# A change to a kernel

A Trainium2 kernel in Tile for eight cores. Each change is traced through the code before it is run; then its result is given, and at the end why.

## The inputs

From the reference program:

~~~python
D_MODEL = 1024
BATCH = 1
SEQ = 1024
DEPTH = 2
CTX_LEN = 256
GRID_W = 64
Q_BLOCK = 128
ROPE_BASE = 10000.0
EPS = 1e-6
GQA_HEADS = 8
GQA_KV_HEADS = 2
GQA_HEAD_DIM = 64
MLA_HEADS = 8
MLA_Q_RANK = 256
MLA_KV_RANK = 128
MLA_NOPE_DIM = 64
MLA_ROPE_DIM = 32
MLA_V_DIM = 64
ATTN_WIDTH = GQA_HEADS * GQA_HEAD_DIM + MLA_HEADS * MLA_V_DIM
ATTN_SPLITS = (GQA_HEADS * GQA_HEAD_DIM, GQA_KV_HEADS * GQA_HEAD_DIM, GQA_KV_HEADS * GQA_HEAD_DIM,
               MLA_Q_RANK, MLA_KV_RANK, MLA_ROPE_DIM, ATTN_WIDTH)
ATTN_IN = (GQA_HEADS + 2 * GQA_KV_HEADS) * GQA_HEAD_DIM + MLA_Q_RANK + MLA_KV_RANK + MLA_ROPE_DIM + ATTN_WIDTH
HY_WIDTH = D_MODEL
HY_ORDER = 2
HY_SHORT = 3
HY_BANDS = 16
HY_EMB = 1 + 2 * HY_BANDS
HY_FFN = 64
HY_FAST_DECAY = 0.3
HY_SLOW_DECAY = 1.5
HY_DECAY_TARGET = 1e-2
kernel_name = "hybrid_gqa_mla_hyena_prefix_dit"
~~~

The reference program's inputs, by name, type and shape, before any split over the cores:

~~~text
x: bfloat16 [1, 1024, 1024]
c: bfloat16 [1, 1024]
ctx: bfloat16 [1, 256, 1024]
c_ctx: bfloat16 [1024]
ada_w: bfloat16 [2, 1024, 3072]
ada_b: bfloat16 [2, 3072]
norm_w: bfloat16 [2, 1024]
attn_w_in: bfloat16 [1, 1024, 2208]
attn_q_norm: bfloat16 [1, 64]
attn_k_norm: bfloat16 [1, 64]
mla_q_norm: bfloat16 [1, 256]
mla_kv_norm: bfloat16 [1, 128]
mla_w_uq: bfloat16 [1, 256, 768]
mla_w_ukv: bfloat16 [1, 128, 1024]
attn_w_out: bfloat16 [1, 1024, 1024]
hy_w_in: bfloat16 [1, 1024, 4096]
hy_conv_w: bfloat16 [1, 3, 3072]
hy_conv_b: bfloat16 [1, 3072]
hy_ffn_w1: bfloat16 [1, 33, 64]
hy_ffn_b1: bfloat16 [1, 64]
hy_ffn_w2: bfloat16 [1, 64, 64]
hy_ffn_b2: bfloat16 [1, 64]
hy_ffn_w3: bfloat16 [1, 64, 4096]
hy_ffn_b3: bfloat16 [1, 4096]
hy_freq: bfloat16 [1, 64]
hy_skip: bfloat16 [1, 2, 1024]
hy_w_out: bfloat16 [1, 1024, 1024]
final_norm_w: bfloat16 [1024]
~~~

## The kernel

This version passes the check below. Parts that the changes do not touch are left out, as marked.

~~~python
import contextlib
import math
import ml_dtypes
import numpy as np
import concourse.bass as bass
import concourse.tile as tile
from concourse import mybir
dt = mybir.dt
AF = mybir.ActivationFunctionType
ALU = mybir.AluOpType
AX = mybir.AxisListType
F32, F16, BF16 = dt.float32, dt.float16, dt.bfloat16
GROUP = [list(range(8))]
EPS = 1e-6
DBG = None
def input_shard_spec():
    r = ("core_a", "core_b", "hbm")
    return {
        "x": (None, r, None),
        "ada_w": (None, None, r),
        "ada_b": (None, r),
        "mla_w_ukv": (None, None, r),
    }
def _tables():
    n = 1024
    f = np.concatenate([np.arange(0, 512, 2), np.arange(1, 512, 2)])
    w = 2.0 * np.pi * (f + 0.5) / n
    t = np.arange(512)
    ang = t[:, None] * w[None, :]
    tabs = np.stack([np.cos(ang), -np.sin(ang), np.cos(ang).T / 512.0, -np.sin(ang).T / 512.0])
    tabs = tabs.reshape(4, 4, 128, 512).transpose(0, 2, 1, 3)
    pos = np.arange(n)
    tt = np.linspace(0.0, 1.0, n, dtype=np.float32)
    wp = ((2.0 * math.pi / n) * pos.astype(np.float32))[:, None]
    bands = np.linspace(1e-4, 15, 16, dtype=np.float32)
    emb = np.concatenate([tt[:, None], np.cos(wp * bands), -np.sin(wp * bands)], axis=-1).T
    hi = emb.astype(np.float16)
    emb2 = np.concatenate([hi, (emb - hi.astype(np.float32)).astype(np.float16)], axis=0)
    deltas = np.linspace(math.log(1e-2) / 1.5, math.log(1e-2) / 0.3, 1024, dtype=np.float32)
    dec = np.exp(-tt[:, None].astype(np.float64) * np.abs(deltas)[None, :])
    dec = dec.reshape(8, 128, 8, 128).transpose(2, 1, 0, 3)
    rows = (pos // 64).astype(np.float32)
    cols = (pos % 64).astype(np.float32)
    def rope(rot):
        q = rot // 4
        inv = 10000.0 ** (-np.arange(q, dtype=np.float32) / q)
        ar, ac = rows[:, None] * inv, cols[:, None] * inv
        c = np.concatenate([np.cos(ar), np.cos(ar), np.cos(ac), np.cos(ac)], 1)
        s = np.concatenate([-np.sin(ar), np.sin(ar), -np.sin(ac), np.sin(ac)], 1)
        return c, s
    c64, s64 = rope(64)
    c32, s32 = rope(32)
    rp = np.concatenate([c64, s64, c32, s32], 1).reshape(8, 128, 192)
    h = lambda a: np.ascontiguousarray(a, dtype=np.float16)
    return h(tabs), h(emb2), h(dec), h(rp)
def kernel(tc: tile.TileContext, ins: dict, outs: list) -> None:
    with contextlib.ExitStack() as es:
        _body(tc, ins, outs, es)
def _body(tc, ins, outs, es):
    nc = tc.nc
    class InOrder:
        def __init__(self, eng):
            self._eng = eng
        def __getattr__(self, name):
            fn = getattr(self._eng, name)
            def call(*a, **k):
                r = fn(*a, **k)
                return tc.keep_in_program_order(r) if hasattr(r, "ins") else r
            return call
    V, S, G, PE, SP = (InOrder(e) for e in (nc.vector, nc.scalar, nc.gpsimd, nc.tensor, nc.sync))
    tabs, emb_np, dec_np, rope_np = _tables()
# ... lines 72 to 76 left out
    d_idb = nc.inline_tensor(np.eye(128, dtype=ml_dtypes.bfloat16), name="idb_tab")
    mem = es.enter_context(tc.sbuf_pool(name="mem", bufs=1))
    pB = es.enter_context(tc.psum_pool(name="pB", bufs=2))
    pS = es.enter_context(tc.psum_pool(name="pS", bufs=2))
    pA = es.enter_context(tc.psum_pool(name="pA", bufs=1))
    pF = es.enter_context(tc.psum_pool(name="pF", bufs=1))
    SIZE = {"P": 68 * 1024, "Y": 58 * 1024, "X": 62 * 1024}
    BASE = {"P": 0, "Y": SIZE["P"], "X": SIZE["P"] + SIZE["Y"]}
    top = {"P": 0, "Y": 0, "X": 0}
    peak = {"P": 0, "Y": 0, "X": 0}
    slots = {}
    def place(reg, shape, d):
        nb = mybir.dt.size(d)
        for n in shape[1:]:
            nb *= n
        o = top[reg]
        top[reg] += -(-nb // 32) * 32
        peak[reg] = max(peak[reg], top[reg])
        return BASE[reg] + o
    def TR_(reg):
        return lambda shape, d, name: mem.tile(shape, d, name=name, offset=place(reg, shape, d))
    T, TP, TY = TR_("X"), TR_("P"), TR_("Y")
    def W(shape, d, name, tag, bufs=2, reg="X"):
        if tag not in slots:
            slots[tag] = [0] + [place(reg, shape, d) for _ in range(bufs)]
        q = slots[tag]
        q[0] += 1
        return mem.tile(shape, d, name=name, offset=q[1 + (q[0] - 1) % bufs])
    def dbg(name, ap):
        if DBG is not None:
            DBG(nc, name, ap)
    cnt = [0]
    def ps(pool, tag, shape, d=F32):
        cnt[0] += 1
        return pool.tile(shape, d, name=f"ps{tag}{cnt[0]}", tag=tag)
    def bc(ap, dim, n):
        shp = list(ap.shape)
        shp.insert(dim, n)
        return ap.unsqueeze(dim).broadcast_to(shp)
    def opened(ap):
        n = ap.shape[1]
        return PE.matmul(ap, zrow[:, 0:128], zrow[:, 0:n], start=True, stop=False)
    triggers = []
    def gather(dst, src, pat="R p f -> S p R f", **kw):
        with tc.collective(replica_groups=GROUP, shared_outs=[dst], sems=1) as cc:
            (recv,) = cc.sems
            cc.remote_dma_broadcast_einops(dst, src, remote_sem=recv, **(kw or {"repeat": pat}))
            triggers.append(cc.last_trigger.ins.name)
            cc.wait_inc(recv, 16, acquire=[dst])
    def after_send(inst):
        tc.add_manual_dep(inst.ins, triggers[-1],
                          mybir.DependencyInfo(mybir.DependencyClass.Sync, mybir.DependencyReason.DATA))
        return inst
    def table(fn):
        if fn is not None:
            S.preload_act_table(fn)
        else:
            S.preload_act_table_set("natural_log_exp_and_others")
    pid = SP.partition_id()
    ada0 = T([128, 8, 384], BF16, "ada0")
    emb2 = T([66, 1024], F16, "emb2")
# ... lines 138 to 152 left out
    S.dma_start(out=idb[:], in_=d_idb[:, :])
    SP.dma_start(out=stc[0:8, :], in_=ins["c"][0].rearrange("(k p) -> k p", p=128))
    S.dma_start(out=stc[8:16, :], in_=ins["c_ctx"].rearrange("(k p) -> k p", p=128))
    SP.dma_start(out=ada0[:], in_=ins["ada_w"][0].rearrange("(k p) c -> p k c", p=128))
    S.dma_start(out=xr[:], in_=ins["x"][0])
    SP.dma_start(out=stg[16:22, :], in_=ins["ada_b"].rearrange("l (k p) -> (l k) p", p=128))
    S.dma_start(out=emb2[:], in_=d_emb[:, :])
    S.dma_start(out=id16[:], in_=d_id16[:, :])
    SP.dma_start(out=stg[0:16, :], in_=ins["norm_w"].rearrange("l (k p) -> (l k) p", p=128))
    SP.dma_start(out=W1a[:, 0:4, :], in_=w_in[:, 0:4, 512:1184])
# ... lines 163 to 169 left out
        SP.dma_start(out=w2s[64 * h:64 * h + 64, :], in_=ins["hy_ffn_w2"][0])
    S.dma_start(out=wqk[:, 0, :], in_=ins["attn_q_norm"][0:1, :].broadcast_to([128, 64]))
    S.dma_start(out=wqk[:, 1, :], in_=ins["attn_k_norm"][0:1, :].broadcast_to([128, 64]))
# ... lines 173 to 193 left out
    VM = TP([128, 10, 66], F16, "VM")
# ... lines 195 to 200 left out
    table(AF.Silu)
    p = ps(pS, "S", [128, 16], BF16)
    PE.transpose(p[:], stc[:], idb[0:16, 0:16])
    cols = TP([128, 38], F32, "cols")
    sT = TP([128, 2, 8], F16, "sT")
    S.activation(sT[:], p[:].rearrange("p (a k) -> p a k", a=2), AF.Silu)
    table(None)
    p = ps(pS, "S", [128, 22], BF16)
    PE.transpose(p[:], stg[:], idb[0:22, 0:22])
    V.tensor_copy(cols[:, 16:38], p[:])
    p = ps(pS, "S", [128, 3, 2])
    for j in range(3):
        for k in range(8):
# ... lines 214 to 216 left out
    MA0 = TP([128, 8, 3, 2], F32, "MA0")
    gather(MA0[:].rearrange("p r j a -> p r (j a)"), mod0[:].rearrange("p j a -> p (j a)"))
    m0 = MA0[:].rearrange("p r j a -> p (r j) a")
    a0 = TY([128, 8, 2], F32, "a0")
    after_send(SP.dma_start(out=W1a[:, 4:8, :], in_=w_in[:, 4:8, 512:1184]))
    rope = TY([128, 192], F16, "rope")
    SP.dma_start(out=rope[:], in_=d_rope[bass.ds(pid, 1), :, :].rearrange("a p c -> (a p) c"))
    for h in range(2):
        SP.dma_start(out=W1b[:, 4 * h:4 * h + 4, :], in_=w_in[:, 4 * h:4 * h + 4, 0:512])
    w3v = lambda ap: ap.rearrange("k (s c) -> k s c", s=4)[:, :, bass.ds(pid * 128, 128)]
    SP.dma_start(out=b3p[0:1, :].rearrange("k (s c) -> k s c", s=4), in_=w3v(ins["hy_ffn_b3"][0:1, :]))
    for h in range(2):
        SP.dma_start(out=w3s[64 * h:64 * h + 64, h, :].rearrange("k (s c) -> k s c", s=4), in_=w3v(ins["hy_ffn_w3"][0]))
    dec = TY([128, 8, 128], F16, "dec")
    SP.dma_start(out=dec[:], in_=d_dec[bass.ds(pid, 1)].rearrange("a p t c -> (a p) t c"))
    cw = ins["hy_conv_w"][0].rearrange("j (s c) -> j s c", s=3)
    for j in range(3):
        SP.dma_start(out=stv[3 * j:3 + 3 * j, :], in_=cw[j, :, bass.ds(pid * 128, 128)])
    cb = ins["hy_conv_b"][0].rearrange("(s c) -> s c", s=3)
    SP.dma_start(out=stv[9:12, :], in_=cb[:, bass.ds(pid * 128, 128)])
    SP.dma_start(out=cx[:], in_=ins["ctx"][0].rearrange("(a p) c -> p a c", p=128))
    wuq = T([128, 2, 768], BF16, "wuq")
    SP.dma_start(out=wuq[:], in_=ins["mla_w_uq"][0].rearrange("(k p) c -> p k c", p=128))
    kvo = (pid // 4) * 64
    WKV = TY([128, 8, 128], BF16, "WKV")
    SP.dma_start(out=WKV[:, :, 0:64], in_=w_in[:, :, bass.ds(512 + kvo, 64)])
    SP.dma_start(out=WKV[:, :, 64:128], in_=w_in[:, :, bass.ds(640 + kvo, 64)])
    wukv = TY([128, 128], BF16, "wukv")
    SP.dma_start(out=wukv[:], in_=ins["mla_w_ukv"][0])
    skr = TP([1, 2, 128], BF16, "skr")
    SP.dma_start(out=skr[:], in_=ins["hy_skip"][0:1, :, bass.ds(pid * 128, 128)])
    tab = TP([128, 4, 4, 512], F16, "tab")
    ms = T([128, 3], F32, "ms")
# ... lines 250 to 254 left out
    def stats(xs_, i0):
        n = len(xs_)
        for i, x_ in enumerate(xs_):
            jk = W([128, 1024], BF16, f"jk{i0 + i}", "jk")
            S.activation(jk[:], x_, AF.Square, scale=1.0 / 32, accum_out=ms[:, i0 + i:i0 + i + 1])
        S.activation(rs[:, i0:i0 + n], ms[:, i0:i0 + n], AF.Ln, bias=eps[:])
        S.activation(rs[:, i0:i0 + n], rs[:, i0:i0 + n], AF.Exp, scale=-0.5)
    def rows_T(x_, i, pool, tag, copy):
        V.tensor_scalar(xh[:, i, :], x_, rs[:, i:i + 1], None, ALU.mult)
        p = ps(pool, tag, [128, 8, 128], F16)
        for k in range(8):
            PE.transpose(p[:, k, :], xh[:, i, k * 128:(k + 1) * 128], id16[:])
        if copy is not None:
            copy(xhT[:, :, i * 128:(i + 1) * 128], p[:])
        return p
    MAGIC = 1.5 * 2.0 ** 23
    I2P = 1.0 / (2.0 * math.pi)
    p = ps(pF, "F", [128, 3], BF16)
    PE.transpose(p[:], st3[:].rearrange("p a b -> p (a b)"), idb[0:3, 0:3])
    fc = T([128, 3], F32, "fc")
# ... lines 275 to 279 left out
    def sine(dst, p, c, between=None):
        xs = W([128, 512], F32, f"xs{c}", "xs")
        kk = W([128, 512], F32, f"kk{c}", "kk")
        V.tensor_scalar(xs[:], p[:], fq[:, 0:1], fq[:, c:c + 1], ALU.mult, ALU.add)
        if between is not None:
            between()
        V.tensor_scalar(kk[:], xs[:], MAGIC, MAGIC, ALU.add, ALU.subtract)
        V.tensor_tensor(xs[:], xs[:], kk[:], ALU.subtract)
        S.activation(dst, xs[:], AF.Sin, scale=2.0 * math.pi)
    p = ps(pF, "F", [128, 512])
    for h in range(2):
        PE.matmul(p[64 * h:64 * h + 64, :], w1s[:], emb2[:, 512 * h:512 * h + 512], start=True, stop=True)
    stats([xr[:]], 0)
    table(AF.Silu)
    px = []
    sine(hid[0][:], p, 1, lambda: px.append(rows_T(xr[:], 0, pS, "S", None)))
    V.tensor_copy(xhT[:, :, 0:128], px[0][:])
    p2_ = ps(pF, "F", [128, 512])
    for h in range(2):
        q = slice(64 * h, 64 * h + 64)
        PE.matmul(p2_[q, :], w2s[q, :], hid[0][q, :], start=True, stop=True)
    V.scalar_tensor_tensor(a0[:], m0[:, 8:16, :], 1.0, bc(cols[:, 16:24], 2, 2), ALU.add, ALU.mult)
    for k in range(8):
        V.tensor_scalar(hTl[:, k, :], xhT[:, k, 0:128], a0[:, k, 0:1], m0[:, k, 0:1], ALU.mult, ALU.add)
    pk = ps(pS, "S", [128, 512])
    pc = ps(pS, "S", [128, 160])
    for k in range(8):
        PE.matmul(pk[:], hTl[:, k, :], W1a[:, k, 0:512], start=(k == 0), stop=(k == 7))
# ... lines 308 to 310 left out
    CT = T([128, 10, 64], F16, "CT")
    ST = T([128, 10, 64], F16, "ST")
# ... lines 313 to 329 left out
    def tap_raw(i, a=0):
        p = ps((pF, pA, pS)[a], "FAS"[a], [128, 4, 128])
        PE.matmul(p[:], hid[1][:, (i % 4) * 128:(i % 4 + 1) * 128], w3s[:, i // 4, :], start=True, stop=False)
        PE.matmul(p[:], ones[:], b3p[:], start=False, stop=True)
        S.copy(taps[:, i], p[:])
        G.tensor_tensor(taps[:, i], taps[:, i], bc(dec[:, i, :], 1, 4), ALU.mult)
# ... lines 336 to 364 left out
    def rot(dst, src, Ct, St, tag, n, d, bcast):
# ... lines 366 to 369 left out
        C_ = bc(Ct, 1, n) if bcast else Ct
        V.tensor_tensor(t1[:], src, C_, ALU.mult)
        for h in range(2):
            for b in range(2) if bcast else [None]:
                if bcast:
                    o_, i_, s_ = (v(t2[:])[:, :, b, h, :], v(src)[:, :, b, 1 - h, :],
                                  bc(St[:, (2 * b + h) * q:(2 * b + h + 1) * q], 1, n))
                else:
                    w = lambda ap: ap.rearrange("p n (b h q) -> p (n b) h q", b=2, h=2)
                    o_, i_, s_ = w(t2[:])[:, :, h, :], w(src)[:, :, 1 - h, :], w(St)[:, :, h, :]
# ... lines 380 to 384 left out
    rot(kpr[:], kpe[:].unsqueeze(1), rope[:, 128:160], rope[:, 160:192], "b", 1, 32, True)
    p = ps(pS, "S", [128, 4, 128], F16)
    PE.transpose(p[:, 0, :], ckn[:], id16[:])
    for h in (8, 9):
# ... lines 389 to 393 left out
    RCV1 = TP([128, 8, 322], F16, "RCV1")
    gather(RCV1[:], SND1[:], rearrange="R p S f -> S p R f")
    top["X"], x_top = 0, top["X"]
    Wg = T([128, 8, 1024], BF16, "Wg")
    top["X"] = x_top
    after_send(SP.dma_start(out=Wg[:, 0:4], in_=w_in[:, 0:4, 1184:2208]))
    V.reduce_sum(m8[:], j1[:, 0:512].rearrange("p (h d) -> p h d", d=64), axis=AX.X)
    p = ps(pS, "S", [128, 2, 128], F16)
    for k in range(2):
        PE.transpose(p[:, k, :], cqn[:, k * 128:(k + 1) * 128], id16[:])
# ... lines 404 to 413 left out
    for n in range(2):
        pm = ps(pS, "S", [128, 384])
        for k in range(2):
            PE.matmul(pm[:], cqT[:, k, :], wuq[:, k, n * 384:n * 384 + 384], start=(k == 0), stop=(k == 1))
# ... lines 418 to 423 left out
    pcT.append(rows_T(cx[:, 1, :], 2, pB, "B", None))
    p = ps(pS, "S", [64, 8, 128], F16)
    for h in range(8):
        PE.transpose(p[:, h, :], qkr[:, h, :], id16[:])
# ... lines 428 to 431 left out
    V.tensor_copy(xhT[:, :, 256:384], pcT[1][:])
    p = ps(pS, "S", [96, 8, 128], F16)
    for h in range(8):
        PE.transpose(p[:, h, :], qm[:, h, :], id16[:])
    KM = TP([128, 8, 128], F16, "KM")
    G.tensor_copy(KM[64:128], RCV1[64:128, :, 0:128])
    V.tensor_copy(SND2[0:96, :, 1, :], p[:])
    RCV2 = TP([128, 8, 2, 128], F16, "RCV2")
    gather(RCV2[:].rearrange("p r a c -> p r (a c)"), SND2[:].rearrange("p s a c -> p s (a c)"), rearrange="R p S f -> S p R f")
    VMp = ps(pF, "F", [128, 8, 64])
    for h in range(2):
        p = ps(pS, "S", [64, 4, 128])
        PE.matmul(p[:], wukv[:, 0:64], RCV1[:, 4 * h:4 * h + 4, 194:322], start=True, stop=True)
        S.copy(KM[0:64, 4 * h:4 * h + 4, :], p[:])
# ... lines 446 to 450 left out
    x1T = TP([128, 8, 128], F16, "x1T")
    fwr = TP([128, 1024], BF16, "fwr")
    top["X"] = 16384
    Wo = T([128, 8, 1024], BF16, "Wo")
    ada1 = T([128, 8, 384], BF16, "ada1")
    after_send(SP.dma_start(out=Wg[:, 4:8], in_=w_in[:, 4:8, 1184:2208]))
    SP.dma_start(out=tab[:, 0], in_=d_tab[0])
    SP.dma_start(out=tab[:, 1], in_=d_tab[1])
    SP.dma_start(out=ada1[:], in_=ins["ada_w"][1].rearrange("(k p) c -> p k c", p=128))
    SP.dma_start(out=Wo[:], in_=ins["attn_w_out"][0].rearrange("(k p) c -> p k c", p=128))
    SP.dma_start(out=tab[:, 2], in_=d_tab[2])
    SP.dma_start(out=tab[:, 3], in_=d_tab[3])
    SP.dma_start(out=fwr[:], in_=ins["final_norm_w"][:].unsqueeze(0).broadcast_to([128, 1024]))
    osend = [T([128, 8, 64], F16, f"osend{h}") for h in range(2)]
    RO = [T([128, 8, 64], F16, f"RO{h}") for h in range(2)]
# ... lines 466 to 476 left out
    for k in range(8):
        if k % 2:
            V.tensor_scalar(hTc[:, k, :], xhT[:, k, 128:384], a0[:, k, 1:2], m0[:, k, 1:2], ALU.mult, ALU.add)
        else:
            S.activation(hTc[:, k, :], xhT[:, k, 128:384], AF.Identity, bias=m0[:, k, 1:2], scale=a0[:, k, 1:2])
    S.copy(VM[:, 0:8, 0:64], VMp[:])
# ... lines 483 to 486 left out
    def gate(k):
        for e in range(2):
            PE.matmul(pg[:, e, :], hTl[:, k, :], Wg[:, k, e * 512:(e + 1) * 512], start=(k == 0), stop=(k == 7))
    def ctx_mm(i):
        for k in range(8):
            PE.matmul(pcx[:, i, 0:128], hTc[:, k, i * 128:i * 128 + 128], WKV[:, k, :], start=(k == 0), stop=(k == 7))
        for k in range(8):
            PE.matmul(pcx[:, i, 128:288], hTc[:, k, i * 128:i * 128 + 128], W1a[:, k, 512:672], start=(k == 0), stop=(k == 7))
        S.activation(j2[:, 0:64], pcx[:, i, 0:64], AF.Square, scale=0.125, accum_out=mc[:, 2 * i:2 * i + 1])
        S.activation(j2[:, 0:128], pcx[:, i, 128:256], AF.Square, scale=128.0 ** -0.5, accum_out=mc[:, 2 * i + 1:2 * i + 2])
    D = 96
    def Kmov(hd, c):
        if c == 2:
            return (KAc, KMc)[hd][:, :]
        return RCV1[:, 4 * c:4 * c + 4, 0:128] if hd == 0 else KM[:, 4 * c:4 * c + 4, :]
    def Kst(hd, j):
        if j >= 8:
            return (KAc, KMc)[hd][:, (j - 8) * 128:(j - 7) * 128]
        return RCV1[:, j, 0:128] if hd == 0 else KM[:, j, :]
    def Vst(hd, j):
        if hd == 1:
            return VM[:, j, 0:65]
        return RCV1[:, j, 128:193] if j < 8 else VAc[:, j - 8, 0:65]
    mx = [TP([128, 8, 3], F32, f"mx{h}") for h in range(2)]
    nm = [TP([128, 8], F16, f"nm{h}") for h in range(2)]
    groups = ((0, 0), (0, 1), (1, 0), (1, 1))
    MM, TR = PE.matmul, PE.transpose
    def ptile(n):
        hd, g = groups[n // 10]
        n %= 10
        p = ps(pS, "S", [128, 512])
        if n < 8:
            i, c = 4 * g + n // 2, n % 2
            MM(p[:], RCV2[:, i, hd, :], Kmov(hd, c), start=True, stop=True)
            V.reduce_max(mx[hd][:, i, c:c + 1], p[:], axis=AX.X)
        else:
            i = 4 * g + 2 * (n - 8)
            for e in range(2):
                MM(p[:, 256 * e:256 * e + 256], RCV2[:, i + e, hd, :], Kmov(hd, 2), start=True, stop=True)
            V.reduce_max(mx[hd][:, i:i + 2, 2], p[:].rearrange("p (a b) -> p a b", a=2), axis=AX.X)
            if n == 9:
                V.tensor_reduce(nm[hd][:, 4 * g:4 * g + 4], mx[hd][:, 4 * g:4 * g + 4, :], axis=AX.X, op=ALU.max, negate=True)
    def rowmax(k):
        hd, g = groups[k]
        p = ps(pF, "F", [128, 4, 128])
        for i in range(4):
            MM(p[D:D + 1, i, :], nm[hd][:, 4 * g + i:4 * g + i + 1], id16[:], start=True, stop=True)
        S.copy(RCV2[D:D + 1, 4 * g:4 * g + 4, hd, :], p[D:D + 1, :, :])
    Pts, accs = {}, {}
    def qstep(n):
        hd, g = groups[n // 5]
        jp = n % 5
        p = ps(pB, "B", [128, 2, 512])
        for e in range(2):
            MM(p[:, e, :], Kst(hd, 2 * jp + e), RCV2[:, 4 * g:4 * g + 4, hd, :], start=True, stop=True)
        Pts[n] = W([128, 2, 512], F16, f"P{n}", "Pt", 6, "P")
        S.activation(Pts[n][:], p[:], AF.Exp)
    def av(n):
        hd, g = groups[n // 5]
        jp = n % 5
        if jp == 0:
            accs[n // 5] = ps(pA, "A", [128, 4, 66])
            opened(accs[n // 5][:].rearrange("p a b -> p (a b)"))
        acc = accs[n // 5]
        for e in range(2):
            j = 2 * jp + e
            for i in range(4):
                MM(acc[:, i, 0:65], Pts[n][:, e, i * 128:(i + 1) * 128], Vst(hd, j), start=False, stop=(j == 9 and i == 3))
        if jp == 4:
            rd = W([128, 4], F32, f"rd{n}", "rd", 2, "P")
            V.reciprocal(rd[:], acc[:, :, 64])
            V.tensor_tensor(osend[hd][:, 4 * g:4 * g + 4, :], acc[:, :, 0:64], bc(rd[:], 2, 64), ALU.mult)
    def ada_layer1():
        p = ps(pF, "F", [128, 3])
        for j in range(3):
            for k in range(8):
                MM(p[:, j:j + 1], ada1[:, k, j * 128:(j + 1) * 128], sT[:, 0, k:k + 1], start=(k == 0), stop=(k == 7))
        V.tensor_tensor(mod1[:], p[:], cols[:, 35:38], ALU.add)
        gather(MA1[:], mod1[:])
    def gated(hd):
        V.tensor_tensor(ogs[hd][:], RO[hd][:].rearrange("p r c -> p (r c)"), sg[:, hd * 512:hd * 512 + 512], ALU.mult)
        p = ps(pF, "F", [128, 4, 128], F16)
        for k in range(4):
            TR(p[:, k, :], ogs[hd][:, k * 128:(k + 1) * 128], id16[:])
        V.tensor_copy(ogT[hd][:], p[:])
    def outproj(h, hd):
        if hd == 0:
            opened(py[h][:].rearrange("p a b -> p (a b)"))
        for c in range(4):
            ct = 4 * h + c
            for k in range(4):
                MM(py[h][:, c, :], Wo[:, 4 * hd + k, ct * 128:(ct + 1) * 128], ogT[hd][:, k, :],
                   start=False, stop=(hd == 1 and k == 3 and c == 3))
    MA1 = TP([128, 8, 3], F32, "MA1")
    a1 = TP([128, 8], F32, "a1")
    b1 = TP([128, 8], F16, "b1")
    p0 = TP([128, 4], F32, "p0")
    m1 = MA1[:].rearrange("p r j -> p (r j)")
    a2a = "R p S f -> S p R f"
    kc = TY([128, 2, 64], F16, "kc")
    cc_ = TY([128, 2, 128], F16, "cc_")
    pec = TY([128, 2, 32], F16, "pec")
    ckc = TY([128, 256], F16, "ckc")
    ptile(0)
    ctx_mm(0)
    ptile(1)
    ctx_mm(1)
    S.activation(rc[:], mc[:], AF.Ln, bias=eps[:])
    S.activation(rc[:], rc[:], AF.Exp, scale=-0.5)
    for i in range(2):
        S.activation(kc[:, i, :], pcx[:, i, 0:64], AF.Copy, scale=rc[:, 2 * i:2 * i + 1])
        S.activation(cc_[:, i, :], pcx[:, i, 128:256], AF.Copy, scale=rc[:, 2 * i + 1:2 * i + 2])
        S.copy(pec[:, i, :], pcx[:, i, 256:288])
    S.copy(VAc[:, :, 0:64], pcx[:, :, 64:128])
    for n in (2, 3, 4, 5):
        ptile(n)
        gate(n - 2)
        if n == 4:
            V.tensor_tensor(kc[:], kc[:], bc(wqk[:, 1, :], 1, 2), ALU.mult)
    S.preload_act_table_set("exp_and_others")
    p = ps(pF, "F", [128, 6, 128], F16)
    for i in range(2):
        PE.transpose(p[0:64, i, :], kc[:, i, :], id16[:])
        PE.transpose(p[:, 2 + i, :], cc_[:, i, :], id16[:])
        PE.transpose(p[64:96, 4 + i, :], pec[:, i, :], id16[:])
    V.tensor_copy(KAc[0:64, :].rearrange("p (a c) -> p a c", a=2), p[0:64, 0:2, :])
    V.tensor_scalar(ckc[:].rearrange("p (a c) -> p a c", a=2), p[:, 2:4, :], cola[:, 2:3], None, ALU.mult)
    S.copy(KMc[64:96, :].rearrange("p (a c) -> p a c", a=2), p[64:96, 4:6, :])
    for n in (6, 7, 8, 9):
        ptile(n)
        if n < 9:
            gate(n - 2)
    gate(7)
    rowmax(0)
    th = T([128, 1024], F16, "th")
    S.activation(sg[:], pg[:].rearrange("p a b -> p (a b)"), AF.Copy, scale=0.5)
    S.activation(th[:], sg[:], AF.Tanh)
    G.tensor_scalar(th[:], th[:], 1.0, None, ALU.add)
    G.tensor_tensor(sg[:], th[:], sg[:], ALU.mult)
    def ctx_mla():
        p = ps(pF, "F", [64, 256])
        PE.matmul(p[:], wukv[:, 0:64], ckc[:], start=True, stop=True)
        S.copy(KMc[0:64, :], p[:])
        p = ps(pA, "A", [128, 2, 64])
        for j in range(2):
            PE.matmul(p[:, j, :], ckc[:, j * 128:(j + 1) * 128], wukv[:, 64:128], start=True, stop=True)
        S.copy(VM[:, 8:10, 0:64], p[:])
    def x_T():
        p = ps(pF, "F", [128, 8, 128], BF16)
        for k in range(8):
            PE.transpose(p[:, k, :], xr[:, k * 128:(k + 1) * 128], idb[:])
        S.copy(xT[:], p[:])
    u16 = dt.uint16
    fslot = [0]
    atap = TY([128, 8, 4, 128], F16, "atap")
    rnc = TP([128, 2], F32, "rnc")
    colv = TP([128, 12], F32, "colv")
    sn = TY([1, 2, 128], F32, "sn")
    def tap_step(i):
        tap_raw(i, fslot[0])
        if i == 3:
            G.memset(taps[0:1, 0, 1::2, :], 0.0)
    def tap_abs(h):
        h = slice(4 * h, 4 * h + 4)
        V.tensor_scalar(atap[:, h].bitcast(u16), taps[:, h].bitcast(u16), 0x7FFF, None, ALU.bitwise_and)
    ncol = TY([128, 2], F16, "ncol")
    def norms():
        p = ps(pF, "F", [128, 2])
        for o in range(2):
            for i in range(16):
                PE.matmul(p[:, o:o + 1], atap[:, i // 2, 2 * o + i % 2, :], ones[:, 0:1], start=(i == 0), stop=(i == 15))
        V.reciprocal(rnc[:], p[:])
        V.tensor_copy(ncol[:], p[:])
    dg = TP([128, 3, 3, 128], F16, "dg")
    cbs = TP([128, 2], F16, "cbs")
    cb2 = TP([128, 1], F32, "cb2")
    cbb = TP([128, 2, 128], F16, "cbb")
    def conv_cols():
        p = ps(pF, "F", [128, 12], BF16)
        PE.transpose(p[:], stv[:], idb[0:12, 0:12])
        V.tensor_copy(colv[:], p[:])
    def norm_cols():
        p = ps(pF, "F", [1, 2, 128])
        for o in range(2):
            PE.matmul(p[:, o, :], ncol[:, o:o + 1], id16[:], start=True, stop=True)
        V.tensor_tensor(sn[:], skr[:], p[:], ALU.mult)
        V.tensor_tensor(taps[0:1, 0, 0::2, :], taps[0:1, 0, 0::2, :], sn[:], ALU.add)
        V.tensor_scalar(rnc[:, 0:1], rnc[:, 0:1], 1.0 / 16, None, ALU.mult)
        for s in range(3):
            for j in range(3):
                G.tensor_scalar(dg[:, s, j, :], id16[:], colv[:, 3 * j + s:3 * j + s + 1],
                                rnc[:, s:s + 1] if s < 2 else 16.0, ALU.mult, ALU.mult)
        G.tensor_tensor(cbs[:], colv[:, 9:11], rnc[:], ALU.mult)
        G.tensor_scalar(cb2[:], colv[:, 11:12], 16.0, None, ALU.mult)
        G.tensor_copy(cbb[:], bc(cbs[:], 2, 128))
    spec = {}
    def late_region():
        top["Y"] = 0
        spec["R"] = TY([128, 2, 4, 4, 128], F16, "KR")
        spec["I"] = TY([128, 2, 4, 4, 128], F16, "KI")
        spec["h"] = TY([128, 8, 4, 128], BF16, "hyw")
        spec["w"] = TY([128, 8, 1024], BF16, "Wo2")
    halves = {}
    def half_dft(j, q):
        hi, ri = q // 2, q % 2
        p = ps((pF, pA, pS)[fslot[0]], "FAS"[fslot[0]], [128, 2, 2, 128])
        for m in range(4):
            PE.matmul(p[:], tab[:, ri, m, j * 128:(j + 1) * 128], taps[:, 4 * hi + m, :, :], start=(m == 0), stop=(m == 3))
        A = W([128, 2, 2, 128], F16, f"A{j}{q}", f"A{q}", 2, "Y")
        S.activation(A[:], p[:], AF.Copy, scale=-1.0 if q == 3 and j < 2 else 1.0)
        halves[q] = A
        KR, KI = spec["R"], spec["I"]
        if q == 1:
            CL, SL = halves[0], halves[1]
            for d in (0, 3):
                V.tensor_tensor(KR[:, :, j, d, :], CL[:, :, 0, :], CL[:, :, 1, :], ALU.add)
                V.tensor_tensor(KI[:, :, j, d, :], SL[:, :, 0, :], SL[:, :, 1, :], ALU.subtract)
        if q == 3:
            CL, SL, CH, SH = (halves[i] for i in range(4))
            f, b = 0, 1
            op = ALU.subtract if j < 2 else ALU.add
            V.tensor_tensor(KR[:, :, j, 1, :], CH[:, :, b, :], SL[:, :, b, :], op)
            V.tensor_tensor(KR[:, :, j, 2, :], CH[:, :, f, :], SL[:, :, f, :], op)
            if j < 2:
                V.tensor_tensor(KI[:, :, j, 1, :], SH[:, :, b, :], CL[:, :, b, :], ALU.subtract)
                V.tensor_tensor(KI[:, :, j, 2, :], CL[:, :, f, :], SH[:, :, f, :], ALU.subtract)
            else:
                V.tensor_tensor(KI[:, :, j, 1, :], CL[:, :, b, :], SH[:, :, b, :], ALU.subtract)
                V.tensor_tensor(KI[:, :, j, 2, :], SH[:, :, f, :], CL[:, :, f, :], ALU.subtract)
    def seq(*fs):
        return lambda: [f() for f in fs]
    tapf = lambda i: (lambda: tap_step(i))
    fill = [ctx_mla, seq(x_T, conv_cols), tapf(3), tapf(4), tapf(5), tapf(6), seq(tapf(7), lambda: tap_abs(0)),
            lambda: tap_abs(1), norms, seq(norm_cols, late_region)]
    cb0 = TP([128, 2, 128], F32, "cb0")
    def shift_cols():
        p = ps(pF, "F", [128, 4])
        for s in range(4):
            for k in range(8):
                MM(p[:, s:s + 1], hyw[:, k, s, :], b1[:, k:k + 1], start=(k == 0), stop=(k == 7))
        V.tensor_copy(p0[:], p[:])
        p = ps(pF, "F", [128, 2, 128])
        for s in range(2):
            MM(p[:, s, :], cbb[:, s, :], id16[:], start=True, stop=True)
        V.tensor_copy(cb0[:], p[:])
    def gate_rows():
        for h in range(2):
            p = ps(pF, "F", [128, 4, 128])
            for e in range(4):
                MM(p[:, e, :], g1[:, 4 * h + e, :], id16[:], start=True, stop=True)
            V.tensor_copy(g1b[:, h * 512:(h + 1) * 512], p[:].rearrange("p a b -> p (a b)"))
    units = [(j, q) for j in range(4) for q in range(4)]
    def filler():
        if fill:
            fill.pop(0)()
        elif units:
            half_dft(*units.pop(0))
    nxt = 10
    for n in range(20):
        qstep(n)
        k = (3, 3, 2, 2, 0)[n % 5] if n < 15 else 0
        for q in range(min(k, 2)):
            ptile(nxt + q)
        if n % 5 == 4 and n < 15:
            rowmax(n // 5 + 1)
        if n == 18:
            shift_cols()
        if n == 19:
            gate_rows()
        if n > 0:
            av(n - 1)
        fslot[0] = 2 if k == 0 and n < 16 else 0
        filler()
        if k == 3:
            ptile(nxt + 2)
        nxt += k
        if n == 6:
            ada_layer1()
        if n == 10:
            gather(RO[0][:], osend[0][:], rearrange=a2a)
            hyw, Wo2 = spec["h"], spec["w"]
            hw_ap = ins["hy_w_in"][0].rearrange("(k p) (s c) -> p k s c", p=128, s=4)
            for s in range(4):
                after_send(SP.dma_start(out=hyw[:, :, s, :], in_=hw_ap[:, :, s, bass.ds(pid * 128, 128)]))
            SP.dma_start(out=Wo2[:], in_=ins["hy_w_out"][0].rearrange("(k p) c -> p k c", p=128))
        if n == 12:
            V.scalar_tensor_tensor(a1[:], m1[:, 8:16], 1.0, cols[:, 24:32], ALU.add, ALU.mult)
            V.tensor_copy(b1[:], m1[:, 0:8])
            G.tensor_copy(g1[:], bc(m1[:, 16:24], 2, 128))
        if n == 15:
            gated(0)
        if n == 16:
            py = [ps(pS, "S", [128, 4, 128]) for h in range(2)]
        if 16 <= n < 18:
            outproj(n - 16, 0)
    av(19)
    gather(RO[1][:], osend[1][:], rearrange=a2a)
    table(None)
    for _ in range(2):
        fslot[0] = 1 - fslot[0]
        filler()
    gated(1)
    pss = ps(pA, "A", [128, 128])
    for h in range(2):
        outproj(h, 1)
        b_ = slice(4 * h, 4 * h + 4)
        V.tensor_tensor(yg[:, b_, :], py[h][:], bc(m0[:, 16 + 4 * h:20 + 4 * h, 0], 2, 128), ALU.mult)
        V.tensor_tensor(x1T[:, b_, :], yg[:, b_, :], xT[:, b_, :], ALU.add)
        S.activation(sq[:, b_, :], x1T[:, b_, :], AF.Square, scale=1.0 / 32)
    for ct in range(8):
        V.tensor_scalar(x1a[:, ct, :], x1T[:, ct, :], a1[:, ct:ct + 1], None, ALU.mult)
        MM(pss[:], ones[:], sq[:, ct, :], start=(ct == 0), stop=(ct == 7))
    S.activation(lr[:], pss[:], AF.Ln, bias=eps[:])
    S.activation(r1[:], lr[:], AF.Exp, scale=-0.5)
    table(AF.Silu)
    for h in range(2):
        V.tensor_tensor(h1[:, 4 * h:4 * h + 4, :], x1a[:, 4 * h:4 * h + 4, :], bc(r1[:], 1, 4), ALU.mult)
    top["X"] = 0
    h2 = [W([128, 8, 4, 128], F16, f"h2{h}", f"h2{h}", 1) for h in range(2)]
    for h in range(2):
        gather(h2[h][:].rearrange("p r k t -> p r (k t)"), h1[:, 4 * h:4 * h + 4, :].rearrange("p k t -> p (k t)"))
    fslot[0] = 1
    for _ in range(6):
        fslot[0] = 1 - fslot[0]
        filler()
    Wf = Wo2[:].bitcast(F16)
    for r in range(8):
        V.tensor_tensor(Wf[:, r, :], Wo2[:, r, :], g1b[:], ALU.mult)
    KR, KI = spec["R"], spec["I"]
    pT = [T([128, 1026], F16, f"pT{s}") for s in range(3)]
    for s in range(3):
        G.memset(pT[s][:, 0:1026:1025], 0.0)
    u = [T([128, 2, 4, 128], F16, f"u{s}") for s in range(2)]
    def proj(s, p, h):
        for n in range(2):
            for k in range(4):
                MM(p[:, n, :], hyw[:, 4 * h + k, s, :], h2[h][:, 4 * n:4 * n + 4, k, :],
                   start=(h == 0 and k == 0), stop=(h == 1 and k == 3))
    def short_tc(s, b):
        q = ps(pS, "S", [128, 4, 128])
        for t4 in range(4):
            t = b * 4 + t4
            for j in range(3):
                MM(q[:, t4, :], pT[s][:, t * 128 + j:t * 128 + j + 128], dg[:, s, j, :], start=(j == 0), stop=(j == 2))
        V.tensor_tensor(u[s][:, b], q[:], bc(cb0[:, s, :], 1, 4), ALU.add)
    def dft(o, j, src):
        p = ps(pS, "S", [128, 2, 256])
        for ri in range(2):
            for m in range(4):
                MM(p[:, ri, :], tab[:, ri, m, j * 128:(j + 1) * 128], src[:, :, m, :], start=(m == 0), stop=(m == 3))
        U = W([128, 2, 256], F16, f"U{o}{j}", "U", 3)
        S.copy(U[:], p[:])
        return U
    def products(o, j, U):
        Pp = W([128, 2, 2, 256], F16, f"Pp{o}{j}", "Pp")
        Qq = W([128, 2, 2, 256], F16, f"Qq{o}{j}", "Qq")
        kr = KR[:, o, j].rearrange("p (a b) c -> p a (b c)", a=2)
        V.tensor_tensor(Pp[:], bc(kr, 2, 2), bc(U[:], 1, 2), ALU.mult)
        ki = KI[:, o, j].rearrange("p (a b) c -> p a (b c)", a=2)
        V.tensor_tensor(Qq[:], bc(ki, 2, 2), bc(U[:], 1, 2), ALU.mult)
        V.tensor_tensor(Pp[:, :, 0, :], Pp[:, :, 0, :], Qq[:, :, 1, :], ALU.subtract)
        V.tensor_tensor(Pp[:, :, 1, :], Pp[:, :, 1, :], Qq[:, :, 0, :], ALU.add)
        Y = W([128, 2, 2, 128], F16, f"Y{o}{j}", "Y", 4)
        pv = Pp[:].rearrange("p a r (b c) -> p (a r) b c", b=2)
        V.tensor_tensor(Y[:].rearrange("p a r c -> p (a r) c"), pv[:, :, 0, :], pv[:, :, 1, :], ALU.add)
        return Y
    def inv0(j, Y):
        for m in range(4):
            for ri in range(2):
                MM(pyc[:, m], tab[:, 2 + ri, j, m * 128:(m + 1) * 128], Y[:, :, ri, :],
                   start=False, stop=(j == 3 and ri == 1 and m % 2 == 1))
    def unit(n=1):
        for _ in range(n):
            fslot[0] = 1 - fslot[0]
            filler()
    pp = [ps(pB, "B", [128, 2, 512]) for s in range(2)]
    proj(0, pp[0], 0)
    proj(1, pp[1], 0)
    proj(0, pp[0], 1)
    S.activation(pT[0][:, 1:1025], pp[0][:].rearrange("p a b -> p (a b)"), AF.Identity, bias=p0[:, 0:1])
    proj(1, pp[1], 1)
    S.activation(pT[1][:, 1:1025], pp[1][:].rearrange("p a b -> p (a b)"), AF.Identity, bias=p0[:, 1:2])
    short_tc(0, 0)
    short_tc(0, 1)
    p2 = ps(pB, "B", [128, 2, 512])
    proj(2, p2, 0)
    U = [dft(0, 0, u[0]), dft(0, 1, u[0])]
    Y = [products(0, 0, U[0])]
    unit(2)
    U.append(dft(0, 2, u[0]))
    Y.append(products(0, 1, U[1]))
    unit(2)
    U.append(dft(0, 3, u[0]))
    Y.append(products(0, 2, U[2]))
    while units:
        unit()
    short_tc(1, 0)
    short_tc(1, 1)
    Y.append(products(0, 3, U[3]))
    proj(2, p2, 1)
    S.activation(pT[2][:, 1:1025], p2[:].rearrange("p a b -> p (a b)"), AF.Identity, bias=p0[:, 2:3])
    pyc = ps(pB, "B", [128, 4, 2, 128])
    for h in range(2):
        opened(pyc[:, 2 * h:2 * h + 2].rearrange("p m a c -> p (m a c)"))
    for j in range(4):
        inv0(j, Y[j])
    z1 = T([128, 2, 4, 128], F16, "z1")
    for m in (0, 2):
        sw = lambda ap: ap[:, :, m:m + 2, :].rearrange("p a m c -> p m a c")
        V.tensor_tensor(sw(z1), pyc[:, m:m + 2], sw(u[1]), ALU.mult)
    u2 = T([128, 1024], BF16, "u2")
    sz = T([128, 1024], BF16, "sz")
    G2 = T([128, 1024], BF16, "G2")
    pyd = ps(pB, "B", [128, 2, 512])
    def inv1(j, Y):
        for a in range(2):
            for ri in range(2):
                MM(pyd[:, a, :], Y[:, a, ri, :], tab[:, 2 + ri, j, :], start=(j == 0 and ri == 0), stop=(j == 3 and ri == 1))
    p3 = ps(pB, "B", [128, 2, 512])
    proj(3, p3, 0)
    U = [dft(1, 0, z1), dft(1, 1, z1)]
    Y = [products(1, 0, U[0])]
    proj(3, p3, 1)
    S.activation(sz[:], p3[:].rearrange("p a b -> p (a b)"), AF.Silu, bias=p0[:, 3:4])
    U.append(dft(1, 2, z1))
    Y.append(products(1, 1, U[1]))
    for n in range(2):
        p = ps((pF, pA)[n], "FA"[n], [128, 512])
        for j in range(3):
            MM(p[:], dg[:, 2, j, :], pT[2][:, n * 512 + j:n * 512 + j + 512], start=(j == 0), stop=(j == 2))
        S.activation(u2[:, n * 512:(n + 1) * 512], p[:], AF.Identity, bias=cb2[:])
        G.tensor_tensor(G2[:, n * 512:(n + 1) * 512], u2[:, n * 512:(n + 1) * 512], sz[:, n * 512:(n + 1) * 512], ALU.mult)
    inv1(0, Y[0])
    U.append(dft(1, 3, z1))
    Y.append(products(1, 2, U[2]))
    po = ps(pB, "B", [128, 2, 512])
    for n in range(2):
        for e in range(4):
            MM(po[:, n, e * 128:(e + 1) * 128], x1T[:, 4 * n + e, :], id16[:], start=(e == 0), stop=False)
    inv1(1, Y[1])
    table(None)
    Y.append(products(1, 3, U[3]))
    inv1(2, Y[2])
    inv1(3, Y[3])
    zT = T([128, 8, 128], BF16, "zT")
    for a in range(2):
        V.tensor_tensor(zT[:, 4 * a:4 * a + 4, :].rearrange("p s t -> p (s t)"), pyd[:, a, :], G2[:, a * 512:(a + 1) * 512], ALU.mult)
    dbg("zT", zT[:])
    RZ = T([128, 8, 128], BF16, "RZ")
    gather(RZ[:], zT[:], rearrange=a2a)
    fs = T([128, 4], F32, "fs")
    jf = T([128, 1024], BF16, "jf")
    for n in range(2):
        for r in range(8):
            MM(po[:, n, :], RZ[:, r, :], Wf[:, r, n * 512:(n + 1) * 512], start=False, stop=(r == 7))
        S.activation(jf[:, n * 512:(n + 1) * 512], po[:, n, :], AF.Square, scale=1.0 / 32, accum_out=fs[:, n:n + 1])
    V.tensor_tensor(fs[:, 2:3], fs[:, 0:1], fs[:, 1:2], ALU.add)
    S.activation(fs[:, 3:4], fs[:, 2:3], AF.Ln, bias=eps[:])
    S.activation(fs[:, 3:4], fs[:, 3:4], AF.Exp, scale=-0.5)
    of = T([128, 1024], BF16, "of")
    FIN = [W([128, 8, 512], BF16, f"FIN{n}", f"h2{n}", 1) for n in range(2)]
    oap = outs[0][0].rearrange("(r p) c -> p r c", p=128)
    for n in range(2):
        c_ = slice(n * 512, (n + 1) * 512)
        V.scalar_tensor_tensor(of[:, c_], po[:, n, :], fs[:, 3:4], fwr[:, c_], ALU.mult, ALU.mult)
        gather(FIN[n][:], of[:, c_])
        (SP if n == 0 else S).dma_start(out=oap[:, :, c_], in_=FIN[n][:])
~~~

## The check

Each version is built for the chip and then run in the instruction-level simulator with its race detector on. The run must end, and the outputs must be finite and agree with the reference within bounds. A version can fail by a data race, a semaphore race, a deadlock, NaN or inf, wrong values, a read of memory that it has not written, or a refusal by the build. The simulator fills memory that was never written with NaN and refuses most reads of bytes that still belong to an earlier tile. Tile gives a tile its slot at its first write; tiles of one tag take their slots in the order in which the code first writes them, while other ready work may be reordered; a deadlock over slots is found when the kernel is built.

## Change 1, to the kernel above

~~~diff
--- before.py
+++ after.py
@@ -5,6 +5,8 @@
 import concourse.bass as bass
 import concourse.tile as tile
 from concourse import mybir
+from concourse.kernels.custom_comms.operand import get_peer_info
+from concourse.libnrt import ArmIdentity
 dt = mybir.dt
 AF = mybir.ActivationFunctionType
 ALU = mybir.AluOpType
@@ -563,8 +565,9 @@
                 MM(p[:, j:j + 1], ada1[:, k, j * 128:(j + 1) * 128], sT[:, 0, k:k + 1], start=(k == 0), stop=(k == 7))
         V.tensor_tensor(mod1[:], p[:], cols[:, 35:38], ALU.add)
         gather(MA1[:], mod1[:])
-    def gated(hd):
+    def og_mul(hd):
         V.tensor_tensor(ogs[hd][:], RO[hd][:].rearrange("p r c -> p (r c)"), sg[:, hd * 512:hd * 512 + 512], ALU.mult)
+    def og_T(hd):
         p = ps(pF, "F", [128, 4, 128], F16)
         for k in range(4):
             TR(p[:, k, :], ogs[hd][:, k * 128:(k + 1) * 128], id16[:])
@@ -720,18 +723,18 @@
             lambda: tap_abs(1), norms, seq(norm_cols, late_region)]
     cb0 = TP([128, 2, 128], F32, "cb0")
     def shift_cols():
-        p = ps(pF, "F", [128, 4])
+        p = ps(pS, "S", [128, 4])
         for s in range(4):
             for k in range(8):
                 MM(p[:, s:s + 1], hyw[:, k, s, :], b1[:, k:k + 1], start=(k == 0), stop=(k == 7))
         V.tensor_copy(p0[:], p[:])
-        p = ps(pF, "F", [128, 2, 128])
+        p = ps(pS, "S", [128, 2, 128])
         for s in range(2):
             MM(p[:, s, :], cbb[:, s, :], id16[:], start=True, stop=True)
         V.tensor_copy(cb0[:], p[:])
     def gate_rows():
         for h in range(2):
-            p = ps(pF, "F", [128, 4, 128])
+            p = ps(pS, "S", [128, 4, 128])
             for e in range(4):
                 MM(p[:, e, :], g1[:, 4 * h + e, :], id16[:], start=True, stop=True)
             V.tensor_copy(g1b[:, h * 512:(h + 1) * 512], p[:].rearrange("p a b -> p (a b)"))
@@ -749,14 +752,18 @@
             ptile(nxt + q)
         if n % 5 == 4 and n < 15:
             rowmax(n // 5 + 1)
-        if n == 18:
+        if n == 14:
             shift_cols()
-        if n == 19:
+        if n == 15:
+            og_mul(0)
             gate_rows()
+        if n == 16:
+            og_T(0)
         if n > 0:
             av(n - 1)
         fslot[0] = 2 if k == 0 and n < 16 else 0
-        filler()
+        if n < 14:
+            filler()
         if k == 3:
             ptile(nxt + 2)
         nxt += k
@@ -773,19 +780,21 @@
             V.scalar_tensor_tensor(a1[:], m1[:, 8:16], 1.0, cols[:, 24:32], ALU.add, ALU.mult)
             V.tensor_copy(b1[:], m1[:, 0:8])
             G.tensor_copy(g1[:], bc(m1[:, 16:24], 2, 128))
-        if n == 15:
-            gated(0)
         if n == 16:
             py = [ps(pS, "S", [128, 4, 128]) for h in range(2)]
-        if 16 <= n < 18:
-            outproj(n - 16, 0)
+        if 17 <= n < 19:
+            outproj(n - 17, 0)
     av(19)
     gather(RO[1][:], osend[1][:], rearrange=a2a)
     table(None)
-    for _ in range(2):
-        fslot[0] = 1 - fslot[0]
-        filler()
-    gated(1)
+    fslot[0] = 0
+    def unit(n=1):
+        for _ in range(n):
+            fslot[0] = 1 - fslot[0]
+            filler()
+    unit(3)
+    og_mul(1)
+    og_T(1)
     pss = ps(pA, "A", [128, 128])
     for h in range(2):
         outproj(h, 1)
@@ -793,6 +802,7 @@
         V.tensor_tensor(yg[:, b_, :], py[h][:], bc(m0[:, 16 + 4 * h:20 + 4 * h, 0], 2, 128), ALU.mult)
         V.tensor_tensor(x1T[:, b_, :], yg[:, b_, :], xT[:, b_, :], ALU.add)
         S.activation(sq[:, b_, :], x1T[:, b_, :], AF.Square, scale=1.0 / 32)
+    unit()
     for ct in range(8):
         V.tensor_scalar(x1a[:, ct, :], x1T[:, ct, :], a1[:, ct:ct + 1], None, ALU.mult)
         MM(pss[:], ones[:], sq[:, ct, :], start=(ct == 0), stop=(ct == 7))
@@ -805,12 +815,9 @@
     h2 = [W([128, 8, 4, 128], F16, f"h2{h}", f"h2{h}", 1) for h in range(2)]
     for h in range(2):
         gather(h2[h][:].rearrange("p r k t -> p r (k t)"), h1[:, 4 * h:4 * h + 4, :].rearrange("p k t -> p (k t)"))
-    fslot[0] = 1
-    for _ in range(6):
-        fslot[0] = 1 - fslot[0]
-        filler()
     Wf = Wo2[:].bitcast(F16)
     for r in range(8):
+        unit()
         V.tensor_tensor(Wf[:, r, :], Wo2[:, r, :], g1b[:], ALU.mult)
     KR, KI = spec["R"], spec["I"]
     pT = [T([128, 1026], F16, f"pT{s}") for s in range(3)]
@@ -855,10 +862,6 @@
             for ri in range(2):
                 MM(pyc[:, m], tab[:, 2 + ri, j, m * 128:(m + 1) * 128], Y[:, :, ri, :],
                    start=False, stop=(j == 3 and ri == 1 and m % 2 == 1))
-    def unit(n=1):
-        for _ in range(n):
-            fslot[0] = 1 - fslot[0]
-            filler()
     pp = [ps(pB, "B", [128, 2, 512]) for s in range(2)]
     proj(0, pp[0], 0)
     proj(1, pp[1], 0)
@@ -872,14 +875,10 @@
     proj(2, p2, 0)
     U = [dft(0, 0, u[0]), dft(0, 1, u[0])]
     Y = [products(0, 0, U[0])]
-    unit(2)
     U.append(dft(0, 2, u[0]))
     Y.append(products(0, 1, U[1]))
-    unit(2)
     U.append(dft(0, 3, u[0]))
     Y.append(products(0, 2, U[2]))
-    while units:
-        unit()
     short_tc(1, 0)
     short_tc(1, 1)
     Y.append(products(0, 3, U[3]))
@@ -934,6 +933,9 @@
     dbg("zT", zT[:])
     RZ = T([128, 8, 128], BF16, "RZ")
     gather(RZ[:], zT[:], rearrange=a2a)
+    FIN = [mem.tile([128, 8, 256], BF16, name=f"FIN{q}", offset=BASE["X"] + 4096 * q) for q in range(4)]
+    for q in range(4):
+        V.memset(FIN[q][:], 0.0)
     fs = T([128, 4], F32, "fs")
     jf = T([128, 1024], BF16, "jf")
     for n in range(2):
@@ -944,10 +946,22 @@
     S.activation(fs[:, 3:4], fs[:, 2:3], AF.Ln, bias=eps[:])
     S.activation(fs[:, 3:4], fs[:, 3:4], AF.Exp, scale=-0.5)
     of = T([128, 1024], BF16, "of")
-    FIN = [W([128, 8, 512], BF16, f"FIN{n}", f"h2{n}", 1) for n in range(2)]
     oap = outs[0][0].rearrange("(r p) c -> p r c", p=128)
-    for n in range(2):
-        c_ = slice(n * 512, (n + 1) * 512)
-        V.scalar_tensor_tensor(of[:, c_], po[:, n, :], fs[:, 3:4], fwr[:, c_], ALU.mult, ALU.mult)
-        gather(FIN[n][:], of[:, c_])
-        (SP if n == 0 else S).dma_start(out=oap[:, :, c_], in_=FIN[n][:])
+    place_of = {a.logical: a.pa for a in (ArmIdentity(k, n=128) for k in range(128))}
+    with tc.collective(replica_groups=GROUP, shared_outs=[f[:] for f in FIN], sems=4) as cc:
+        for q in range(4):
+            c_ = slice(q * 256, (q + 1) * 256)
+            V.scalar_tensor_tensor(of[:, c_], po[:, q // 2, (q % 2) * 256:(q % 2) * 256 + 256], fs[:, 3:4], fwr[:, c_], ALU.mult, ALU.mult)
+        for arm in tc.SwitchCoreId(n=128, engines=[mybir.EngineType.Pool]):
+            r = arm.logical % 8
+            base = arm.logical - r
+            to = get_peer_info(arm.pa, place_of[base])
+            for q in range(4):
+                cc.remote_dma(FIN[q][:, r, :], of[:, q * 256:(q + 1) * 256], remote_sem=cc.sems[q], pid=to.peer_pid,
+                              routing_id=to.peer_routing_id, dma_engine_mask=to.peer_dma_mask)
+            if r == 0:
+                n = sum(bin(get_peer_info(place_of[base + i], arm.pa).peer_dma_mask).count("1") for i in range(8))
+                for q in range(4):
+                    cc.wait_inc(cc.sems[q], n, acquire=[FIN[q][:]])
+    for q in range(4):
+        (SP, S)[q % 2].dma_start(out=oap[:, :, q * 256:(q + 1) * 256], in_=FIN[q][:])
~~~

### Trace

1. Hunks in order.
   - Imports: adds `get_peer_info` and `ArmIdentity`.
   - `gated` is split into `og_mul` (V, reads `RO`, `sg`) and `og_T` (tag F, then `ogT`).
   - `shift_cols` and `gate_rows` move from tag F to tag S.
   - Main loop: `shift_cols` 18→14, `gate_rows` 19→15, `og_mul(0)` at 15, `og_T(0)` at 16, `outproj(·,0)` at 17 and 18, filler only for `n < 14`.
   - Tail: `unit` defined earlier, `unit(3)`, a single `unit()`, and eight in the `Wf` loop; the later units are removed.
   - Output: four `FIN` tiles at fixed offsets, zeroed. Point-to-point sends go to rank 0 on four semaphores, followed by four output DMAs.

2. Does every filter unit still run before its reader? `fill` has ten entries, popped at n=0..9. The last, `seq(norm_cols, late_region)`, runs at n=9, so `spec` exists at n=10. Trips 10 to 13 pop units 0..3 (j=0). `unit(3)` pops 4..6, the single `unit()` pops 7, and the `Wf` loop pops 8..15. That makes 4+3+1+8 = 16, all of `units`. The first `products` call comes after `KR, KI = spec["R"], spec["I"]`, which follows the loop. Order within a j is kept, so `halves[0..3]` hold the right j when q=3 combines them. Each `A{q}` tag has two buffers and is used once per j. The removed `while units` had nothing left to do.

3. Which PSUM slots do the units take? `fslot[0] = 0` precedes `unit(3)`, giving 1, 0, 1: tags A, F, A. The first A follows `av(19)`, whose accumulator is drained by the reciprocal and the multiply into `osend`, both already issued on V. `og_T(1)` takes F after the F unit's copy. The next `unit()` flips to 0, which is F, after `V.tensor_copy(ogT...)`. `pss` (tag A) is first written in the `ct` loop, after both A units. The first `Wf` trip flips to 1, A, after `S.activation(lr[:], pss[:], ...)` has read `pss`. No tile waits on a later reader.

4. Can tag S, with two slots, deadlock against `py`? At n=14, k=0, so no `ptile` runs and `nxt` has reached 40. `shift_cols` takes two S tiles, each drained by V. At n=15 `gate_rows` takes two more, each drained into `g1b`. `py` is created at n=16 and first written by `opened` in `outproj(0,0)` at n=17 and `outproj(1,0)` at n=18. It is held through `outproj(h,1)`. Between those points the S users are none: filler is off from n=14, and the tail units use only F and A. After the `yg` reads S is free for `short_tc` and `dft`. The old choice of F for these two helpers was needed because `py` was live at n=18; at 14 and 15 it is not.

5. Are the moved reads written in time? `shift_cols` reads `hyw`, `b1` and `cbb`. The `hyw` DMAs are issued at the end of n=10, `b1` is written at the end of n=12, and `cbb` by `norm_cols` at n=9. `gate_rows` reads `g1`, written at n=12. `og_mul(0)` reads `RO[0]`, gathered at n=10 from `osend[0]`, whose last block `av(9)` is issued earlier in trip 10. `ogT[0]` is written at n=16 and read at 17. Tile's semaphores order each of these by access. The allocation of `g1b` is left out, so whether its earlier write meets a live neighbour cannot be read here; `p0` and `cb0` are plain `TP` tiles.

6. Is accumulation in `shift_cols` still sound in a single S bank? Four columns each open with `start=(k == 0)`, and each column finishes its eight matmuls before the next opens. The Trainium skill's PSUM page says a `first_mm` clears bits over the bank, not data. Column s is complete when s+1 clears, so its data stays. `proj`-style interleaving does not occur here.

7. Does `FIN` overlap anything live? Each tile is 8·256·2 = 4096 bytes, so four cover X+0..16384. `h2[0]` and `h2[1]` are 8192 bytes each from X+0, the same span. Their last reader is `proj(3, p3, 1)`, well before the memsets. `pT` starts at 16384. The old `FIN` used the same bytes, and this region is closed.

8. Can a peer's send race with rank 0's memset? The memsets precede `tc.collective(... shared_outs=[f[:] for f in FIN], sems=4)` in program order, and every peer's send is issued inside it. Tile's collectives have ready signals that peers wait for, and `shared_outs` names all four tiles, so the signal depends on the memset. Rank 0's output DMAs follow `wait_inc(..., acquire=[FIN[q][:]])`.

9. Are the counts right? A sender r uses `get_peer_info(arm.pa, place_of[base]).peer_dma_mask`. Rank 0 sums the popcount of `get_peer_info(place_of[base + i], arm.pa)` for i=0..7, the same ordered pairs. For r=0, i=0 is the self-send, which is issued too. Slot q has its own semaphore, so chunk 1 cannot fill chunk 0's count. This matches the DMA page's warning that transfers in flight on one semaphore can fill each other's count. That each masked engine adds one fits the old wait of 16 for eight senders, though the builder's increment for `remote_dma` is not printed. Destination `FIN[q][:, r, :]` and source columns `q*256` agree with the output slice.

10. What do ranks 1..7 output? They never receive or wait, so their `FIN` stays at the memset zero and their output DMAs write zeros. Is that compared? The output is a full copy per core in the old code, and the printed check does not say which copy is taken. The memsets make those bytes defined, so neither NaN nor an unwritten read appears. This is the one point that could yield wrong values and stays open.

11. Are the operands of the final multiply legal? `po` is the only PSUM tensor input, with `fs` and `fwr` in SBUF, all starting at partition 0. `po[:, q // 2, ...256]` stays inside one bank, after both halves' squares on S were summed into `fs`. `FIN` memsets on V are plain SBUF writes.

12. Weighing. Slots, unit count, moved reads, region bytes and semaphore counts all close on printed lines. The riskiest new access is the remote write into rank 0's `FIN`, closed by `shared_outs` before the send and `cc.wait_inc(cc.sems[q], n, acquire=[FIN[q][:]])` before the read. The remaining risk is zero output on seven cores if every copy is compared, then a builder limit on the arm switch. A pass is expected, with wrong values as the leading alternative.

Verdict before the run: it passes the check (chance of passing: 70 in 100).

### Result

The version passed the check.

## Why change 1 passed

A near version read memory that it had not written, or went out of bounds:

~~~text
concourse.bass_interp.WorkerFailure: Worker process crashed during simulation: 1 (exit code 1), 2 (exit code 1), 3 (exit code 1), 4 (exit code 1), 5 (exit code 1), 6 (exit code 1), 7 (exit code 1), 8 (exit code 1)
Worker 1 raised RuntimeError: Attempt to read data for sbuf tensor KR_1045 (id: 158) accessed memory that's potentially conflicting with
- cx_122 (line 99, id: 17)
(The other workers' errors are in this exception's `raised`, and on stderr.)
~~~

From that version to this one:

~~~diff
--- before.py
+++ after.py
@@ -793,5 +793,5 @@
             fslot[0] = 1 - fslot[0]
             filler()
-    unit(2)
+    unit(3)
     og_mul(1)
     og_T(1)
@@ -934,4 +934,7 @@
     RZ = T([128, 8, 128], BF16, "RZ")
     gather(RZ[:], zT[:], rearrange=a2a)
+    FIN = [mem.tile([128, 8, 256], BF16, name=f"FIN{q}", offset=BASE["X"] + 4096 * q) for q in range(4)]
+    for q in range(4):
+        V.memset(FIN[q][:], 0.0)
     fs = T([128, 4], F32, "fs")
     jf = T([128, 1024], BF16, "jf")
@@ -944,5 +947,4 @@
     S.activation(fs[:, 3:4], fs[:, 3:4], AF.Exp, scale=-0.5)
     of = T([128, 1024], BF16, "of")
-    FIN = [mem.tile([128, 8, 256], BF16, name=f"FIN{q}", offset=BASE["X"] + 4096 * q) for q in range(4)]
     oap = outs[0][0].rearrange("(r p) c -> p r c", p=128)
     place_of = {a.logical: a.pa for a in (ArmIdentity(k, n=128) for k in range(128))}
@@ -964,3 +966,2 @@
     for q in range(4):
         (SP, S)[q % 2].dma_start(out=oap[:, :, q * 256:(q + 1) * 256], in_=FIN[q][:])
-    print(peak)
~~~

Sixteen units, `(j, q)` for four j and four q, must run before the `products` calls read what they together write in `KR` and `KI`. The change deletes the safety net `while units:`, so the count alone guarantees this, and one lost call would break it.

The loop's `if n < 14:` pops ten `fill` entries, then units 0 to 3. `unit(3)` pops 4 to 6, the lone `unit()` pops 7, and the eight trips of the `Wf` loop pop 8 to 15. The total is 4+3+1+8 = 16.

The near version has `unit(2)`, so only 15 run and `(3, 3)` stays in the list. That call alone writes `KR[:, :, j, 1, :]` and `KR[:, :, j, 2, :]` for j = 3. `late_region` resets `top["Y"]`, so `KR` reuses bytes of earlier tiles. The simulator refuses a read of bytes still owned by another tile, and the message names `KR_1045` against `cx_122`. The reading instruction is likely the first in `products(0, 3, U[3])`, which takes `KR[:, o, j]` with all four blocks; the message does not name it. `unit(3)` restores the missing call. The diff also moves and zeroes `FIN` and drops a `print`; the message concerns neither. That rule is the simulator's, shown by the message; the count comes from the code.

On a chip. No chip run of this version is shown, and a pass in the simulator leaves that open.

The trace in hindsight. The forecast was right. Step 2 decided it: its 4+3+1+8 = 16 is correct and is the count the near version missed by one.

Step 10 is right that ranks 1 to 7 never receive, but false in "or wait": the arms announce different totals, so the output DMAs after the join wait for the largest, and the join pads the other arms up to it. Ranks 1 to 7 therefore do wait, on a padded count.

The pass settles step 10's doubt about zeros on seven cores: the check accepts them. It also settles the doubts about `g1b` in step 5 and the increment per engine in step 9 as far as the simulator goes. Step 8's ready-signal dependency on the memset, and step 9's increment, rested on builder behaviour not printed, so step 12's "all close on printed lines" claims too much.

To carry over. When deferred work is redistributed over fixed calls and the draining `while` loop is removed, count the calls against the list's length before the first reader of what the last entry writes.
